# A change to a kernel

A Trainium2 kernel in Tile. Each change is traced through the code before it is run; then its result is given, and at the end why.

## The inputs

From the reference program:

~~~python
D_MODEL = 1024
BATCH = 1
SEQ = 1024
DEPTH = 2
GRID_W = 64
CTX_LEN = 256
N_MIXERS = 2
HEAD_DIM = 64
N_HEADS = D_MODEL // HEAD_DIM
A_KV_HEADS = 4
A_GROUPS = N_HEADS // A_KV_HEADS
A_WINDOW = 128
A_BLOCK = 128
A_INNER = N_HEADS * HEAD_DIM
A_KV_DIM = A_KV_HEADS * HEAD_DIM
A_IN_DIM = 2 * A_INNER + 2 * A_KV_DIM
B_KH_MAX = 8
B_KW = 16
B_QW = 16
B_REG_W = 2 * B_KW
B_INNER = N_HEADS * HEAD_DIM
B_IN_DIM = 4 * B_INNER
ROPE_BASE = 10000.0
LN_EPS = 1e-5
NEG_INF = -1e30
DEEPNORM_ALPHA = (2.0 * DEPTH) ** 0.25
DEEPNORM_BETA = (8.0 * DEPTH) ** -0.25
N_LAYERS_A = (DEPTH + 1) // 2
N_LAYERS_B = DEPTH // 2
kernel_name = "hybrid_window_gqa_neighbourhood_diffusion_trunk"
_drawn_inputs = setup_inputs
def setup_inputs(seed: int = 0) -> dict:
    key = jax.random.key(seed)
    ks = jax.random.split(key, 14)
    f32 = jnp.float32
    d = D_MODEL
    return {
        "x": jax.random.normal(ks[0], (BATCH, SEQ, d), f32),
        "c": jax.random.normal(ks[1], (BATCH, d), f32),
        "ctx": jax.random.normal(ks[2], (BATCH, CTX_LEN, d), f32),
        "c_ctx": jax.random.normal(ks[3], (d,), f32),
        "w_ada": jax.random.normal(ks[4], (DEPTH, d, 3 * d), f32) * d ** -0.5,
        "b_ada": 0.01 * jax.random.normal(ks[5], (DEPTH, 3 * d), f32),
        "ln_g": 1.0 + 0.05 * jax.random.normal(ks[6], (DEPTH, d), f32),
        "ln_b": 0.02 * jax.random.normal(ks[7], (DEPTH, d), f32),
        "a_w_in": jax.random.normal(ks[8], (N_LAYERS_A, d, A_IN_DIM), f32) * d ** -0.5,
        "a_w_out": jax.random.normal(ks[9], (N_LAYERS_A, A_INNER, d), f32) * (A_INNER ** -0.5 * DEEPNORM_BETA),
        "a_sink": 0.5 * jax.random.normal(ks[10], (N_LAYERS_A, N_HEADS), f32),
        "b_w_in": jax.random.normal(ks[11], (N_LAYERS_B, d, B_IN_DIM), f32) * d ** -0.5,
        "b_w_out": jax.random.normal(ks[12], (N_LAYERS_B, B_INNER, d), f32) * (B_INNER ** -0.5 * DEEPNORM_BETA),
        "b_rel_bias": 0.5 * jax.random.normal(ks[13], (N_LAYERS_B, N_HEADS, 2 * B_KH_MAX - 1, 2 * B_KW - 1), f32),
    }
def setup_inputs(seed=0):
    import zlib
    import numpy as np
    out = dict(_drawn_inputs(seed))
    spreads = {}
    factors = {'b_ada': 8.0, 'a_sink': 34.269, 'b_rel_bias': 4.999, 'ctx': 2.826}
    for name, (base, spread) in spreads.items():
        noise = np.random.default_rng([zlib.crc32(name.encode()), seed]).standard_normal(out[name].shape)
        drawn = base * np.exp(spread * noise) if base else spread * noise
        out[name] = __import__('jax').numpy.asarray(drawn.astype(out[name].dtype))
    for name, factor in factors.items():
        out[name] = (out[name] * factor).astype(out[name].dtype)
    return out
~~~

## The kernel

This version passes the check below. Parts that the changes do not touch are left out, as marked.

~~~python
import math
from contextlib import ExitStack, nullcontext
import ml_dtypes
import numpy as np
import concourse.bass as bass
import concourse.tile as tile
from concourse import bacc, mybir
from concourse.bass_utils import run_bass_kernel_spmd
F32 = mybir.dt.float32
F32R = mybir.dt.float32r
BF16 = mybir.dt.bfloat16
AF = mybir.ActivationFunctionType
ALU = mybir.AluOpType
PSUM = bass.MemoryType.PSUM
DRAM = bass.MemoryType.DRAM
P = 128
D = 1024
S = 1024
C = 256
T = S + C
NH = 16
KT = D // P
ALPHA = math.sqrt(2.0)
EPS = 1e-5
NEG = -1e30
SWAP = [(j + 16) % 32 for j in range(32)]
CHUNKS = ((0, 512), (512, 512), (1024, 256))
AHEAD_A, LIFT_A = 3, 80
AHEAD_B, LIFT_B = 3, 40
BARE_B = 108
GATED_LAST = 1 << 20
SEG = (7, 7, 7, 7, 7, 7, 6, 0)
def f32(ap):
    return ap.bitcast(F32)
class Split:
    def __init__(self, hi, lo):
        self.hi, self.lo = hi, lo
class Tokens:
    def __init__(self, pool, name):
        self.t = [
            [pool.tile([P, KT, n], F32R, tag=f"{x}{c}", bufs=1, name=f"{name}{x}{c}") for c, (_, n) in enumerate(CHUNKS)]
            for x in "hl"
        ]
    def at(self, kt, tok):
        c = min(tok.start // 512, 2)
        return [t[c][:, kt, tok.start - c * 512 : tok.stop - c * 512] for t in self.t]
class OutWeights:
    def __init__(self, pool, name):
        self.pool, self.name, self.t = pool, name, {}
    def half(self, nh):
        self.t[nh] = [self.pool.tile([P, KT, 512], F32R, tag=f"{x}{nh}", bufs=1, name=f"{self.name}{x}{nh}") for x in "hl"]
    def at(self, kt, sl):
        nh, c = sl.start // 512, sl.start // 512 * 512
        return [t[:, kt, sl.start - c : sl.stop - c] for t in self.t[nh]]
def build(tc, i, out):
    nc = tc.nc
    mm = nc.tensor.matmul
    dma = nc.sync.dma_start
    es = ExitStack()
    def pool(name, side="left", **kw):
        st = ExitStack()
        p = st.enter_context(tc.tile_pool(name=name, bufs=1, side=side, reuse_waits="tile", **kw))
        return p, st
    dr = es.enter_context(tc.tile_pool(name="dr", bufs=1, space=DRAM))
    ps = es.enter_context(tc.tile_pool(name="ps", bufs=1, space=PSUM))
    def psbig(name):
        return ps.tile([P, 1024], F32, tag="big", bufs=2, name=name)
    def psone(name):
        return ps.tile([P, 512], F32, tag="one", bufs=4, name=name)
    cp = es.enter_context(tc.tile_pool(name="cp", bufs=1, side="left"))
    cr, cr_st = pool("cr", "right")
    ident = cp.tile([P, P], F32, name="ident")
    cT = cp.tile([P, KT, 2], F32, name="cT")
    nc.scalar.dma_start(cT, i["cT"])
    bad = cp.tile([P, 64], F32, name="bad")[:, 0:52]
    sel = bad[:, 48:52]
    lnc = cp.tile([P, 2, KT], F32, name="lnc")
    half = cr.tile([P, 1], F32, name="half")
    nc.vector.memset(half, -0.5)
    dcol = cp.tile([P, 32, 2], F32, name="dcol")
    colA = cp.tile([P, 2, KT], F32, name="colA")
    colB = cp.tile([P, 2, KT], F32, name="colB")
    kdA = dr.tile([2, 256, T], F32, name="kdA")
    vdA = dr.tile([T, 4, P], F32, name="vdA")
    ogd = dr.tile([8, P, T], F32, name="ogdA")
    ogs = dr.tile([7, 2, P, S], F32, name="ogdB")
    zdd = dr.tile([S, D], F32, name="zdd")
    qdB = [dr.tile([2, P, S], F32, name=f"qdB{p}") for p in range(8)]
    kdB = [dr.tile([2, P, T], F32, name=f"kdB{p}") for p in range(8)]
    vdB = [dr.tile([T, 4, P], F32, name=f"vdB{q}") for q in range(4)]
    wp, wp_st = pool("wp", "left")
    def lift(n):
        return tc.high_priority(n) if n else nullcontext()
    def raw_tile(name):
        return wp.tile([P, 512], F32, tag="wraw", bufs=2, name=name)
    class Weights:
        def __init__(self, srcs):
            self.srcs = srcs
            self.raw, self.got = {}, {}
            self.nl = self.ns = 0
            self.cap = NA
        def load(self, upto):
            while self.nl < min(upto, self.cap):
                j = self.nl
                self.raw[j] = pp.tile([P, 512], F32, tag="wraw", bufs=4, name=f"wr{j}") if j < 8 else raw_tile(f"wr{j}")
                dma(self.raw[j], self.srcs[j])
                self.nl += 1
        def split(self, upto):
            while self.ns < min(upto, self.cap):
# ... lines 110 to 112 left out
                if j in VALUES:
                    t = pp.tile([P, 2, 512], F32R, tag="wada", bufs=10, name=f"wv{j}")
                    hi, lo = t[:, 0], t[:, 1]
                else:
                    hi = wp.tile([P, 512], F32R, tag="whi", bufs=4, name=f"wh{j}")
                    lo = wp.tile([P, 512], F32R, tag="wlo", bufs=4, name=f"wl{j}")
                nc.scalar.copy(hi, r)
                e = nc.vector if 0 < j < 8 or j >= NA and j % 2 else nc.gpsimd
                if j == 1:
                    self.second = lambda lo=lo, r=r, hi=hi: nc.vector.tensor_tensor(lo, r, f32(hi), ALU.subtract)
                else:
                    e.tensor_tensor(lo, r, f32(hi), ALU.subtract)
                self.got[j] = (hi, lo)
                self.ns += 1
    srcs, pos = [], {}
    def add_w(key, aps):
        pos[key] = len(srcs)
        srcs.extend(aps)
    KEYS, VALUES = (0, 1, 4, 5), (2, 3, 6, 7)
    for h in range(2):
        srcs.extend([i["wAk"][nt, h] for nt in range(2)] + [i["wAv"][2 * h + q] for q in range(2)])
    for p in range(8):
        add_w(("Aq", p), [i["wAq"][p, h] for h in range(2)])
        add_w(("Ag", p), [i["wAg"][p, h] for h in range(2)])
    NA = len(srcs)
    for p in range(8):
        add_w(("Bk", p), [i["wBk"][p, h] for h in range(2)])
        add_w(("Bq", p), [i["wBq"][p, h] for h in range(2)])
        if p % 2 == 0:
            add_w(("Bv", p // 2), [i["wBv"][p // 2, q] for q in range(4)])
        add_w(("Bg", p), [i["wBg"][p, h] for h in range(2)])
    w = Weights(srcs)
    def proj_pieces(j0, u, chunks, evac):
        pieces = []
        state = {}
        def piece(ci, t0, n, kq):
            def run():
                if ci == 0 and kq == 0:
                    w.split(j0 + 2)
                    w.split(j0 + 4)
                    w.load(j0 + 6)
                if kq == 0:
                    state["ps"] = psone(f"pj{j0}_{ci}")
                pt = state["ps"]
                for kt in (kq,):
                    hi, lo = w.got[j0 + kt // 4]
                    sl = slice((kt % 4) * P, (kt % 4 + 1) * P)
                    rh, rl = u.at(kt, slice(t0, t0 + n))
                    mm(pt[:, :n], hi[:, sl], rh, start=kt == 0, stop=False)
                    mm(pt[:, :n], hi[:, sl], rl, start=False, stop=False)
                    mm(pt[:, :n], lo[:, sl], rh, start=False, stop=kt == KT - 1)
                if kq == 7:
                    evac(pt, t0, n)
            return (3 * 0.425 * n, run)
        for ci, (t0, n) in enumerate(chunks):
            for kq in range(8):
                pieces.append(piece(ci, t0, n, kq))
        return pieces
    def vproj_pieces(j0, u, evac, b0=0):
        pieces = []
        state = {}
        def piece(b, t, kq):
            def run():
# ... lines 176 to 181 left out
                if t == 0 and kq == 0:
                    state[b] = psone(f"pv{j0}_{b}")
                pt = state[b][:, t * 256 : (t + 1) * 256]
                tok = slice((2 * b + t) * P, (2 * b + t + 1) * P)
                for kt in (2 * kq, 2 * kq + 1):
                    hi, lo = w.got[j0 + kt // 2 if j0 >= 0 else VALUES[kt // 2]]
                    sl = slice((kt % 2) * 256, (kt % 2 + 1) * 256)
                    lh, ll = u.at(kt, tok)
                    mm(pt, lh, hi[:, sl], start=kt == 0 and t == 0, stop=False)
                    mm(pt, lh, lo[:, sl], start=False, stop=False)
# ... lines 192 to 194 left out
            return (6 * 109, run)
        for bs in ((0, 1), (2,), (3,), (4,)) if b0 == 0 and j0 == pos["Bv", 0] else [(b,) for b in range(b0, 5)]:
            for kq in range(4):
                pieces += [piece(b, t, kq) for b in bs for t in range(2)]
        return pieces
    def st_tile(pl):
        return pl.tile([P, 2, 512], F32R, tag="st", bufs=2, name="st")
    def v_evac(pl, vd):
        def evac(pt, b):
            st = st_tile(pl)
            for t in range(2):
                v = st[:, t].rearrange("p (h l d) -> p h l d", h=4, l=2)
                src = pt[:, t * 256 : (t + 1) * 256].rearrange("p (h d) -> p h d", h=4)
                nc.scalar.activation(v[:, :, 0, :], src, AF.Copy, scale=0.5)
                nc.vector.scalar_tensor_tensor(v[:, :, 1, :], src, 0.5, f32(v[:, :, 0, :]), ALU.mult, ALU.subtract)
            t0 = 2 * b * P
            dma(vd[t0 : t0 + 2 * P].rearrange("(t p) h e -> p t (h e)", p=P), f32(st))
        return evac
    def g_evac(pl, g):
        def evac(pt, t0, n):
            th = pl.tile([P, 512], F32, tag="ra", bufs=1, name="th")
            nc.scalar.activation(th[:, :n], pt[:, :n], AF.Tanh, scale=0.5)
            nc.vector.scalar_tensor_tensor(
                g[:, t0 : t0 + n], th[:, :n], 1.0, pt[:, :n], ALU.add, ALU.mult
            )
        return evac
    def merge(att, fill, lead=0.0):
        ta = sum(a[0] for a in att) or 1.0
        tf = sum(f[0] for f in fill)
        ia = jf = 0
        ca = cf = 0.0
        while ia < len(att) or jf < len(fill):
            need = att[ia][2] if ia < len(att) and len(att[ia]) > 2 else 0
            if jf < len(fill) and (ia == len(att) or jf < need or cf - lead <= ca * (tf - lead) / ta):
                cf += fill[jf][0]
                fill[jf][1]()
                jf += 1
            else:
                ca += att[ia][0]
                att[ia][1]()
                ia += 1
    class Sub:
        pass
    def sm_first(pl, sc, width, bias, scale, init, name):
        s = Sub()
        s.w = width
        s.t = pl.tile([P, 656], F32, tag="s", bufs=3, name=f"s_{name}")
        st = pl.tile([P, 16], F32, tag="m", bufs=4, name=f"m_{name}")
        s.m, s.sum, s.rs = (st[:, x : x + 1] for x in range(3))
        outp, in1 = s.t[:, :width], bias
        if len(bias.shape) == 3:
            outp = outp.rearrange("p (a b) -> p a b", a=bias.shape[1])
            sc = sc.rearrange("p (a b) -> p a b", a=bias.shape[1])
        nc.vector.tensor_tensor_reduce(
            outp, sc, in1, scale, init if init is not None else 3e38, ALU.add, ALU.min, accum_out=s.m
        )
        n = width
        if init is not None:
            nc.gpsimd.tensor_copy(s.t[:, width : width + 1], init)
            n += 1
        nc.scalar.activation(s.t[:, :n], s.t[:, :n], AF.Exp, bias=s.m, scale=-1.0, accum_out=s.sum)
        return s
    def sm_second(s):
        nc.vector.reciprocal(s.rs, s.sum)
        nc.gpsimd.tensor_scalar(s.t[:, : s.w], s.t[:, : s.w], s.rs, 1.0, ALU.mult, ALU.mult)
    def sm_transpose(s, order, pt, hl, name):
        n = len(order)
        tp = psbig(f"T_{name}")
        for k, src in enumerate(order):
            nc.tensor.transpose(tp[:, k * P : (k + 1) * P], s.t[:, src * P : (src + 1) * P], ident)
        tv = tp[:, : n * P].rearrange("p (k q) -> p k q", k=n)
        a = name[0] == "A"
        with lift(20 if a else 0):
            nc.scalar.copy(pt.hi[:, :n, hl, :], tv)
        with lift(60 if a else 0):
            nc.vector.tensor_tensor(pt.lo[:, :n, hl, :], tv, f32(pt.hi[:, :n, hl, :]), ALU.subtract)
    def pt_tile(pl, name):
        return Split(
            pl.tile([P, 5, 2, P], F32R, tag="pth", bufs=2, name=f"pth_{name}"),
            pl.tile([P, 5, 2, P], F32R, tag="ptl", bufs=2, name=f"ptl_{name}"),
        )
    def wo_load(src, j):
        r = f32(wp.tile([P, 512], F32R, tag="whi" if j % 2 else "wlo", bufs=4, name=f"wor{j}"))
        dma(r, src[j % 8][:, HALVES[j // 8]])
        return r
    def wo_split(wo, r, j, engines):
        kt, sl = j % 8, HALVES[j // 8]
        if kt == 0:
            wo.half(j // 8)
        hi, lo = wo.at(kt, sl)
        nc.scalar.copy(hi, r)
        engines[j % len(engines)].tensor_tensor(lo, r, f32(hi), ALU.subtract)
    def wo_piece(wo, src, j):
        wo_split(wo, wo_load(src, j), j, (nc.gpsimd, nc.vector))
    def gate_rows(dst, src):
        pg = psbig("gate")
        for j in range(KT):
            nc.tensor.transpose(pg[:, j * P : (j + 1) * P], src[:, j : j + 1].to_broadcast([P, P]), ident)
        nc.scalar.copy(dst, pg)
    def og_load(b):
        rs = []
        for k0 in range(0, KT, 4):
            r = raw_tile("ogr").rearrange("p (k t) -> p k t", k=4)
            dma(r, ogd[k0 : k0 + 4, :, b * P : (b + 1) * P].rearrange("k p t -> p k t"))
            rs.append(r)
        return rs
    def ogs_load(b, alloc):
        o = []
        for k0 in range(0, KT - 1, 4):
            n = min(4, KT - 1 - k0)
            t = alloc(k0 // 4, n)
            for x in range(2):
                dma(f32(t[x]), ogs[k0 : k0 + n, x, :, b * P : (b + 1) * P].rearrange("k p t -> p k t"))
            o += [(t[0][:, k], t[1][:, k]) for k in range(n)]
        return o
    def og_home(pl, tag, bufs=1):
        t = pl.tile([P, 2, KT - 1, P], F32R, tag=tag, bufs=bufs, name="og")
        return lambda k, n: [t[:, x, 4 * k : 4 * k + n] for x in range(2)]
    def og_spare(k, n):
        return [
            wp.tile([P, 512], F32R, tag=x, bufs=4, name="og")[:, : n * P].rearrange("p (k t) -> p k t", k=n)
            for x in ("whi", "wlo")
        ]
    def og_split(pl, rs, tag):
        t = pl.tile([P, 2, KT, P], F32R, tag=tag, bufs=1, name="og")
        k0 = 0
        for r in rs:
            ks = slice(k0, k0 + r.shape[1])
            nc.scalar.copy(t[:, 0, ks], r)
            nc.vector.tensor_tensor(t[:, 1, ks], r, f32(t[:, 0, ks]), ALU.subtract)
            k0 = ks.stop
        return [(t[:, 0, k], t[:, 1, k]) for k in range(k0)]
    def og_small(rs):
        o = []
        for r in rs:
            n = r.shape[1]
            h, l = (
                wp.tile([P, 512], F32R, tag=x, bufs=4, name="og")[:, : n * P].rearrange("p (k t) -> p k t", k=n)
                for x in ("whi", "wlo")
            )
            nc.scalar.copy(h, r)
            nc.vector.tensor_tensor(l, r, f32(h), ALU.subtract)
            o += [(h[:, k], l[:, k]) for k in range(n)]
        return o
    HALVES = (slice(0, 512), slice(512, 1024))
    def part_of(y, sl):
        if len(y) == 3 and sl.start == 768:
            return y[2][:, : sl.stop - sl.start]
        nh, c = sl.start // 512, sl.start // 512 * 512
        return y[nh][:, sl.start - c : sl.stop - c]
    def out_part(y, sl, o, w, kts):
        yy = part_of(y, sl)
        for kt in kts:
            h, l = o[kt]
            wh, wl = w.at(kt, sl)
            mm(yy, h, wh, start=kt == 0, stop=False)
            mm(yy, h, wl, start=False, stop=False)
            mm(yy, l, wh, start=False, stop=kt == KT - 1)
    def ln_stats(pl, st):
        mv = pl.tile([P, 2], F32, tag="mv", bufs=2, name="mv")
        rs = pl.tile([P, 2], F32, tag="rsd", bufs=2, name="rsd")
        nc.vector.bn_aggr(mv, st)
        nc.vector.tensor_scalar(rs[:, 0:1], mv[:, 1:2], EPS, None, ALU.add)
        nc.gpsimd.tensor_tensor(rs[:, 1:2], rs[:, 0:1], half, ALU.pow)
        return mv, rs
    up, up_st = pool("uA", "left")
    uA = Tokens(up, "uA")
    ap_, ap_st = pool("apool", "right")
    pp, pp_st = pool("p0", "right")
    th0 = pp.tile([P, KT, 2], F32, name="th0")
    sil = pp.tile([P, KT, 32], F32, name="sil")
    nc.gpsimd.memset(sil, 0.0)
    zero = pp.tile([P, 512], BF16, name="zero")
    nc.vector.memset(zero, 0.0)
    def warm(out, n):
        for _ in range(n):
            mm(out, zero[:, 0:P], zero, start=True, stop=True)
    warm(psone("warm"), 12)
    nc.scalar.activation(th0, cT, AF.Tanh, scale=0.5)
    nc.vector.scalar_tensor_tensor(th0, th0, 1.0, cT, ALU.add, ALU.mult)
    nc.vector.tensor_scalar(sil[:, :, 0:2], th0, 0.5, None, ALU.mult)
    cos = ap_.tile([P, S], F32, name="cos")
    sin = ap_.tile([P, S], F32, name="sin")
    msk = ap_.tile([P, 1152], BF16, name="msk")
    nsk = ap_.tile([P, NH], F32, name="nsk")
    adc = pp.tile([P, KT, 2, 2], F32, name="adc")
    def rope_evac(store, pl, bufs):
        def evac(pt, t0, n):
            if t0 >= S:
                store(pt[:, :n], t0, n)
                return
            a = pl.tile([P, 512], F32, tag="ra", bufs=bufs, name="ra")
            b = pl.tile([P, 512], F32, tag="rb", bufs=bufs, name="rb")
            nc.vector.stream_shuffle(b, pt, SWAP)
            nc.vector.tensor_tensor(a, pt, cos[:, t0 : t0 + n], ALU.mult)
            nc.gpsimd.tensor_tensor(b, b, sin[:, t0 : t0 + n], ALU.mult)
            nc.vector.tensor_tensor(a, a, b, ALU.add)
            store(a, t0, n)
        return evac
    def k_store(nt):
        def store(src, t0, n):
            st = st_tile(pp)
            nc.scalar.copy(st[:, 0, :n], src)
            nc.vector.tensor_tensor(st[:, 1, :n], src, f32(st[:, 0, :n]), ALU.subtract)
            dma(kdA[:, nt * P : (nt + 1) * P, t0 : t0 + n].rearrange("l p t -> p l t"), f32(st[:, :, :n]))
        return store
# ... lines 401 to 404 left out
    def mod_load(kt, upto):
        wada[kt] = [pp.tile([P, 4, 2 * P], F32, tag="wada", bufs=10, name="wada") for _ in range(2)]
        for hf in range(2):
            dma(wada[kt][hf], i["wadaC"][kt, hf])
        if kt == 0:
            dma(bad, i["bada"])
            nc.vector.tensor_scalar(bad[:, 8:16], bad[:, 8:16], 1.0, None, ALU.add)
        w.load(upto)
        raws[kt] = pp.tile([P, T], F32, tag="hraw", bufs=4, name="hraw")
        dma(raws[kt], i["hT"][:, kt, :])
    def mod_rows(kt):
        ws = wada.pop(kt)
        burst = kt > 0
        for n, hf in enumerate((1, 0) if burst else (0, 1)):
            for r in range(2):
                for x in range(2):
                    for kh in range(2):
# ... lines 422 to 425 left out
                        )
                        if kt == 1 or burst and n + r + x + kh:
                            tc.keep_in_program_order(ins)
        rows[kt] = pp.tile([P, P], F32, tag="rows", bufs=2, name="rows")
# ... lines 430 to 432 left out
    def mod(kt):
        pa = kc[:, 768 + 4 * kt : 772 + 4 * kt]
        mm(pa, rows.pop(kt), sel, start=True, stop=True)
        ins = nc.vector.tensor_tensor(
            adc[:, kt],
            pa.rearrange("p (x v) -> p x v", x=2),
            bad[:, kt : kt + 9 : 8].unsqueeze(2).to_broadcast([P, 2, 2]),
            ALU.add,
        )
        if kt == 2:
            tc.keep_in_program_order(ins)
    def u_make(kt):
        r = raws.pop(kt)
        for c, (t0, n) in enumerate(CHUNKS):
            v, tok = c // 2, slice(t0, t0 + n)
            x = r[:, tok]
            sc, sh = adc[:, kt, 1, v : v + 1], adc[:, kt, 0, v : v + 1]
            if c == 0 and kt:
                nc.scalar.activation(x, x, AF.Identity, bias=sh, scale=sc)
            elif c == 2 and not kt:
                nc.gpsimd.tensor_scalar(x, x, sc, sh, ALU.mult, ALU.add)
            else:
                nc.vector.tensor_scalar(x, x, sc, sh, ALU.mult, ALU.add)
            if c == 1 and kt == 0:
                tc.keep_in_program_order(w.second())
            hi, lo = uA.at(kt, tok)
            nc.scalar.copy(hi, x)
            nc.vector.tensor_tensor(lo, x, f32(hi), ALU.subtract)
    def k_mm(kt, which=slice(None), fixed=False):
        ps = []
        for c, (t0, n) in enumerate(CHUNKS):
            for nt in range(2):
                hi, lo = w.got[KEYS[2 * (kt // 4) + nt]]
                sl = slice((kt % 4) * P, (kt % 4 + 1) * P)
                rh, rl = uA.at(kt, slice(t0, t0 + n))
                pt = kps[c, nt] if c < 2 else kc[:, nt * C : nt * C + C]
                ps.append((pt, hi[:, sl], rh, dict(start=kt == 0 and (c < 2 or nt == 0), stop=False)))
                ps.append((pt, lo[:, sl], rh, dict(start=False, stop=False)))
                ps.append((pt, hi[:, sl], rl, dict(start=False, stop=kt == KT - 1 and (c < 2 or nt == 1))))
        for p in ps[which]:
            ins = mm(*p[:3], **p[3])
            if fixed:
                tc.keep_in_program_order(ins)
    def v_mm(kt):
        hi, lo = w.got[VALUES[kt // 2]]
        sl = slice((kt % 2) * 256, (kt % 2 + 1) * 256)
        for t in range(4):
            lh, ll = uA.at(kt, slice(t * P, (t + 1) * P))
            pt = vps[:, t * 256 : (t + 1) * 256]
            mm(pt, lh, hi[:, sl], start=kt == 0 and t % 2 == 0, stop=False)
            mm(pt, lh, lo[:, sl], start=False, stop=False)
            mm(pt, ll, hi[:, sl], start=False, stop=kt == KT - 1 and t % 2 == 1)
# ... lines 485 to 515 left out
    dma(nsk, i["sink"])
    nc.vector.tensor_scalar(nsk, nsk, -1.0, None, ALU.mult)
    dma(msk, i["maskA"])
    dhalf = cp.tile([P, 24, 2], F32, name="dhalf")
    gh, sums = [], []
    def dot_sum():
        if sums:
            t, acc = sums.pop()
            tc.keep_in_program_order(nc.scalar.activation(t, t, AF.Copy, scale=0.5, accum_out=acc))
    def dot_half(h, j):
        def run():
            dot_sum()
            if j == 0:
                gh.clear()
                for v in range(2):
                    t = px.tile([P, 512], F32, tag=f"gh{v}", bufs=1, name="gh")
                    dma(t, bass.AP(i["cr"].tensor, v * D + h * 512, [[0, P], [1, 512]]))
                    th = px.tile([P, 512], F32, tag="gw", bufs=2, name="gth")
                    nc.scalar.activation(th, t, AF.Tanh, scale=0.5)
                    nc.vector.scalar_tensor_tensor(t, th, 1.0, t, ALU.add, ALU.mult)
                    gh.append(t)
            acc = dhalf if h else dcol
            t = px.tile([P, 512], F32, tag="gw", bufs=2, name="gw")
            dma(t, i["wadaT"][j, :, h * 512 : (h + 1) * 512])
            o = ap_.tile([P, 512], F32, tag="ra", bufs=1, name="gj")
            nc.vector.tensor_tensor_reduce(o, t, gh[0], 0.5, 0.0, ALU.mult, ALU.add, accum_out=acc[:, j, 0:1])
            nc.gpsimd.tensor_tensor(t, t, gh[1], ALU.mult)
            sums.append((t, acc[:, j, 1:2]))
        return (0.0, run, 0)
    def dots_end():
        dot_sum()
        for v in range(2):
            d = dcol[:, 0:24, v]
            nc.vector.tensor_tensor(d, d, dhalf[:, 0:24, v], ALU.add)
            nc.vector.tensor_tensor(d, d, bad[:, 16:40], ALU.add)
            shift, scale = dcol[:, 8:16, v], dcol[:, 16:24, v]
            nc.vector.scalar_tensor_tensor(colA[:, v, :], scale, 1.0, lnc[:, 0, :], ALU.add, ALU.mult)
            nc.vector.scalar_tensor_tensor(colB[:, v, :], scale, 1.0, lnc[:, 1, :], ALU.add, ALU.mult)
            nc.vector.tensor_tensor(colB[:, v, :], colB[:, v, :], shift, ALU.add)
    dots = [dot_half(h, j) for h in range(2) for j in range(24)]
    evs = []
    for c, (t0, n) in enumerate(CHUNKS):
        for nt in range(2):
            pt = kps[c, nt] if c < 2 else kc[:, nt * C : nt * C + C]
            evs.append((1.0, lambda nt=nt, pt=pt, t0=t0, n=n: rope_evac(k_store(nt), pp, 2)(pt, t0, n)))
    merge(evs, [])
    for b in range(2):
        v_evac(pp, vdA)(vps[:, b * 512 : (b + 1) * 512], b)
    merge([], vproj_pieces(-1, uA, v_evac(pp, vdA), 2))
    pp_st.close()
    pq, pq_st = pool("attA", "right")
    qA, gA, kA, vA = {}, {}, {}, {}
    def q_store(p):
        def store(src, t0, n):
            if t0 == 0:
                for h in range(2):
                    qA[2 * p + h] = pq.tile([P, T], F32R, tag="qA", bufs=4, name=f"qA{2 * p + h}")
            for h in range(2):
                q = qA[2 * p + h]
                a = slice(h * 64, h * 64 + 64)
                b = slice(64 - h * 64, 128 - h * 64)
                nc.scalar.copy(q[a, t0 : t0 + n], src[a])
                nc.vector.tensor_tensor(q[b, t0 : t0 + n], src[a], f32(q[a, t0 : t0 + n]), ALU.subtract)
        return store
    def qprojA(p):
        return proj_pieces(pos["Aq", p], uA, CHUNKS, rope_evac(q_store(p), ap_, 1))
    def gprojA(p):
        def gev(pt, t0, n):
            if t0 == 0:
                gA[p] = pq.tile([P, T], F32, tag="gA", bufs=2, name=f"gA{p}")
            g_evac(ap_, gA[p])(pt, t0, n)
        return proj_pieces(pos["Ag", p], uA, CHUNKS, gev)
    def k_load(kv, l):
        k = pq.tile([P, T], F32R, tag="kA", bufs=3, name=f"kA{kv}_{l}")
        for x in range(2):
            dma(f32(k[x * 64 : x * 64 + 64]), kdA[l, kv * 64 : kv * 64 + 64, :])
        kA[kv, l] = k
    def v_loadA(kv):
        v = pq.tile([P, 10, P], F32R, tag="vA", bufs=2, name=f"vA{kv}")
        dma(f32(v), vdA[:, kv, :].rearrange("(t p) e -> p t e", p=P))
        vA[kv] = v
    subsA = [(p, b, h) for p in range(8) for b in range(10) for h in range(2)]
    stA, ptA, pvA = {}, {}, {}
    def tilesA(b):
        if b >= 8:
            return [8, 9]
        return list(range(max(0, b - 1), min(8, b + 2))) + [8, 9]
    def qkA(k):
        p, b, h = subsA[k]
        q = qA[2 * p + h]
        sc = psbig(f"S_A{k}")
        ql = q[:, b * P : (b + 1) * P]
        n = len(tilesA(b)) * P - 256
        for l in range(2):
            kk = kA[p // 2, l]
            if n:
                t0 = tilesA(b)[0] * P
                mm(sc[:, 512 - n : 512], ql, kk[:, t0 : t0 + n], start=l == 0, stop=l == 1)
            mm(sc[:, 512:768], ql, kk[:, S:T], start=l == 0, stop=l == 1)
        if b == 0:
            m = msk[:, 128:640]
        elif b == 7:
            m = msk[:, 640:1152]
        elif b >= 8:
            m = msk[:, 384:640]
        else:
# ... lines 622 to 625 left out
    def trA(k):
        p, b, h = subsA[k]
        if h == 0:
            ptA[p, b] = pt_tile(px, f"A{k}")
        s = stA.pop(k)
        sm_transpose(s, list(range(s.w // P)), ptA[p, b], h, f"A{k}")
    def pvA_fn(p, b, part):
        if b % 2 == 0 and part == 0:
            pvA[p] = psone(f"pvA{p}_{b}")
        o = pvA[p][:, (b % 2) * 256 : (b % 2) * 256 + 256]
        tl = tilesA(b)
        pt = ptA[p, b]
        for k, t in enumerate(tl):
            x = (pt.lo if part else pt.hi)[:, k].rearrange("p h q -> p (h q)")
            mm(o, vA[p // 2][:, t, :], x, start=k == 0 and not part, stop=part == 1 and k == len(tl) - 1)
        if not part:
            return
        del ptA[p, b]
        if b % 2 == 1:
            tmp = px.tile([P, 2, P], F32, tag="otmp", bufs=1, name="otmp")
            pv = pvA[p].rearrange("p (b h q) -> p b h q", b=2, h=2)
            heads = [(h, slice(h * 64, h * 64 + 64)) for h in range(2)]
            for h, hs in heads:
                nc.scalar.copy(tmp[hs], pv[64:128, :, h, :])
            for h, hs in heads:
                nc.vector.tensor_tensor(tmp[hs], pv[0:64, :, h, :], tmp[hs], ALU.add)
            tok = slice((b - 1) * P, (b + 1) * P)
            g = gA[p][:, tok]
            nc.gpsimd.tensor_tensor(g, tmp.rearrange("p b q -> p (b q)"), g, ALU.mult)
            if p == 7:
                dma(ogd[p][:, tok], g)
            elif b == 9:
                dma(ogd[p], gA[p])
    def att_steps(subs, qk, st, tr, pv, last_of_unit, costs, need, ahead, rise, split=False):
        seq = []
        n = len(subs)
        for k in range(-ahead, n + 2 + split):
            row = []
            def t_piece(k=k):
                if k + 1 < n:
                    with lift(rise(k)):
                        sm_second(st[k + 1])
                if k >= 0:
                    tr(k)
            def s_piece(k=k):
                qk(k + ahead)
            def v_piece(k=k):
                pv(k - 2)
            def v_first(k=k):
                pv(k - 2, 0)
            def v_second(k=k):
                pv(k - 3, 1)
            if -1 <= k < n:
                row.append((costs[0] if k >= 0 else 0.0, t_piece, 0))
            if k + ahead < n:
                row.append((costs[1], s_piece, 0))
            if split and 0 <= k - 2 < n and last_of_unit(k - 2):
                row.append((costs[2] / 2, v_first, 0))
            elif split and k - 3 >= 0 and last_of_unit(k - 3):
                row.append((costs[2] / 2, v_second, need(k - 3, k + ahead)))
            elif not split and k - 2 >= 0 and last_of_unit(k - 2):
                row.append((costs[2], v_piece, need(k - 2, k + ahead)))
            seq.append(row)
        return seq
    G7_AT = (8, 24, 40)
    def needA(k, kq):
        p, b, _ = subsA[k]
        if b % 2 == 0 or p != min(kq // 20, 7):
            return 0
        c = (b >= 4) + (b >= 8)
        return G7_AT[c] if p == 7 else 8 * (c + 1)
    rowsA = att_steps(
        subsA, qkA, stA, trA, lambda k, x: pvA_fn(*subsA[k][:2], x), lambda k: subsA[k][2] == 1,
        (545, 545, 1090), needA, AHEAD_A, lambda k: LIFT_A, True,
    )
    k_load(0, 0)
    k_load(0, 1)
    v_loadA(0)
    merge([], qprojA(0))
    px, px_st = pool("attA2", "right")
    for p in range(8):
        att = [x for row in rowsA[p * 20 : (p + 1) * 20] for x in row]
        if p % 2 == 0 and p:
            k_load(p // 2, 1)
        if p % 2 == 1 and p < 7:
            att.insert(20, (0.0, lambda p=p: k_load(p // 2 + 1, 0), 0))
            att.insert(24, (0.0, lambda p=p: v_loadA(p // 2 + 1), 0))
        if p < 7:
            n = len(att)
            for g in range(SEG[p]):
                att.insert(3 + g * (n // SEG[p] + 1), dots.pop(0))
            if not dots:
                att.append((0.0, dots_end, 0))
            merge(att, gprojA(p) + qprojA(p + 1), lead=0.0)
        else:
            att += [x for row in rowsA[8 * 20 :] for x in row]
            g7, fill = gprojA(7), []
            woA = OutWeights(up, "woA")
            for n, piece in enumerate(g7):
                fill.append(piece)
                if n >= 8:
                    fill.append((200.0, lambda j=n - 8: wo_piece(woA, i["wAo"], j)))
            assert len(fill) == G7_AT[2]
            oA0, yA0, zA0 = [], [], []
            def og_first():
                oA0.extend(og_small(og_load(0)))
                yA0.extend(psone(f"yA0_{nh}") for nh in range(2))
                for sl, x in zip(HALVES, ("whi", "wlo")):
                    zA0.append(f32(wp.tile([P, 512], F32R, tag=x, bufs=4, name="zA0")))
                    dma(zA0[-1], i["htok"][0][:, sl])
            fill.append((0.0, og_first))
            for n in range(2 * KT):
                fill.append((300.0, lambda n=n: out_part(yA0, HALVES[n // KT], oA0, woA, (n % KT,))))
            gts = up.tile([P, 2, D], F32, tag="l2", bufs=1, name="gates")
            att.insert(-8, (0.0, lambda: gate_rows(gts[:, 0], dcol[:, 0:8, 0]), 0))
            merge(att[:-6], fill, lead=1500.0)
            gate_rows(gts[:, 1], dcol[:, 0:8, 1])
            raw = og_load(1)
            merge(att[-6:], [])
    px_st.close()
    pq_st.close()
# ... lines 747 to 749 left out
    oa, oa_st = pool("outA", "right")
    w.cap = len(srcs)
    w.split(NA + 4)
    def u_from(b, zn):
        v = 1 if b >= 8 else 0
        tok = slice(b * P, (b + 1) * P)
        for hf in range(2):
            ks = slice(4 * hf, 4 * hf + 4)
            ut = oa.tile([P, 4, P], F32, tag="ut", bufs=1, name="ut")
# ... lines 759 to 762 left out
            for k in range(4):
                kt = 4 * hf + k
                src, dst = tp[:, k * P : (k + 1) * P], ut[:, k, :]
                if b < 8:
                    src = src.rearrange("p (r j c) -> p j r c", r=2, c=8)
                    dst = dst.rearrange("p (j r c) -> p j r c", r=2, c=8)
                nc.vector.tensor_scalar(dst, src, colA[:, v, kt : kt + 1], colB[:, v, kt : kt + 1], ALU.mult, ALU.add)
            for c in range(2) if b < 8 else (2,):
                if b < 8:
# ... lines 772 to 775 left out
                else:
                    src = ut
                    hi, lo = uB.at(ks, tok)
                nc.scalar.copy(hi, src)
                nc.gpsimd.tensor_tensor(lo, src, f32(hi), ALU.subtract)
    pend = None
    for b in range(10):
        z = oa.tile([P, D], F32, tag="z", bufs=2, name="z")
# ... lines 784 to 798 left out
        for sl, yy, x in zip(HALVES, yh, zA0) if b == 0 else ((slice(0, D), y, z),):
            nc.vector.tensor_tensor(yy, yy, g[:, sl], ALU.mult)
            nc.vector.scalar_tensor_tensor(z[:, sl], x, ALPHA, yy, ALU.mult, ALU.add)
        st = oa.tile([P, 2, 6], F32, tag="stat", bufs=2, name="stat")
        for nh in range(2):
            nc.vector.bn_stats(st[:, nh, :], z[:, HALVES[nh]])
        mv, rs = ln_stats(oa, st)
        nc.vector.scalar_tensor_tensor(rs[:, 0:1], mv[:, 0:1], -1.0, rs[:, 1:2], ALU.mult, ALU.mult)
        nc.scalar.activation(z, z, AF.Identity, bias=rs[:, 0:1], scale=rs[:, 1:2])
        if b < 8:
            dma(zdd[b * P : (b + 1) * P, :], z)
        pend = (b, z)
    def k_evac(dst, pl):
        def evac(pt, t0, n):
            st = st_tile(pl[-1])
            nc.scalar.activation(st[:, 0, :n], pt[:, :n], AF.Copy, scale=0.125)
            nc.vector.scalar_tensor_tensor(st[:, 1, :n], pt[:, :n], 0.125, f32(st[:, 0, :n]), ALU.mult, ALU.subtract)
            dma(dst[:, :, t0 : t0 + n].rearrange("l p t -> p l t"), f32(st[:, :, :n]))
        return evac
    def q_evac(dst, pl):
        def evac(pt, t0, n):
            st = st_tile(pl[-1])
            nc.scalar.copy(st[:, 0, :n], pt[:, :n])
            nc.vector.tensor_tensor(st[:, 1, :n], pt[:, :n], f32(st[:, 0, :n]), ALU.subtract)
            dma(dst[:, :, t0 : t0 + n].rearrange("l p t -> p l t"), f32(st[:, :, :n]))
        return evac
    evp = [oa]
    k0 = proj_pieces(pos["Bk", 0], uB, CHUNKS, k_evac(kdB[0], evp))
    q0 = proj_pieces(pos["Bq", 0], uB, CHUNKS[:2], q_evac(qdB[0], evp))
    for _, f in k0[:16]:
        f()
# ... lines 830 to 836 left out
    mskB = bp.tile([P, 2, 384], BF16, name="mskB")
    dma(mskB, i["maskB"])
    bias = [bp.tile([P, 2, 640], F32, name=f"bias{n}") for n in range(2)]
    for t in bias:
        nc.gpsimd.memset(t[:, :, 384:640], 0.0)
    gB = {}
    def gprojB(p):
        def gev(pt, t0, n):
            if t0 == 0:
                gB[p] = bp.tile([P, S], F32, tag="gB", bufs=2, name=f"gB{p}")
            g_evac(bp, gB[p])(pt, t0, n)
        return proj_pieces(pos["Bg", p], uB, CHUNKS[:2], gev)
    def kqvB(p):
        if p == 0:
            r = q0[8:] + k0[16:]
        else:
            r = proj_pieces(pos["Bk", p], uB, CHUNKS, k_evac(kdB[p], evp))
            r += proj_pieces(pos["Bq", p], uB, CHUNKS[:2], q_evac(qdB[p], evp))
        if p % 2 == 0:
            r += vproj_pieces(pos["Bv", p // 2], uB, v_evac(bp, vdB[p // 2]))
        return r
    qB, kB, vB, eB = {}, {}, {}, {}
    def head_load(h):
        p, a = h // 2, h % 2
        q = bp.tile([P, S], F32R, tag="qB", bufs=2, name=f"qB{h}")
# ... lines 862 to 864 left out
        for l in range(2):
            k = bp.tile([P, T], F32R, tag=f"kB{l}", bufs=2, name=f"kB{h}_{l}")
# ... lines 867 to 869 left out
        v = bp.tile([P, 10, P], F32R, tag="vB", bufs=2, name=f"vB{h}")
        dma(f32(v), vdB[h // 4][:, h % 4, :].rearrange("(t p) e -> p t e", p=P))
        vB[h] = v
    def e_load(h):
        e = bp.tile([P, 16, 31], F32, tag="er", bufs=2, name=f"er{h}")
        dma(e.rearrange("p a b -> p (a b)"), bass.AP(i["rel"].tensor, h * 32 * 31, [[31, 16], [1, 8], [1, 16 * 31]]))
        eB[h] = e
    def rev(a, n):
        return slice(a, a - n if a >= n else None, -1)
    def bias_make(h):
        e = eB.pop(h)
        for x in range(2):
            for d in range(3):
                ds = slice(d * P, (d + 1) * P)
                nc.vector.tensor_tensor(
                    bias[h % 2][:, x, ds].rearrange("p (a b) -> p a b", b=8),
                    e[:, rev(15, 16), rev(23 - 8 * d, 8)],
                    mskB[:, x, ds].rearrange("p (a b) -> p a b", b=8),
                    ALU.add,
                )
    subsB = [(h, jp, r) for h in range(NH) for jp in range(4) for r in range(2)]
# ... lines 891 to 897 left out
        t0, t1 = max(j - 1, 0) * P, min(j + 2, 8) * P
# ... lines 899 to 908 left out
    def trB(k):
        h, jp, r = subsB[k]
        if r == 0:
            t = bp.tile([P, 2, 5, 2, P], F32R, tag="pt", bufs=2, name=f"pt_B{k}")
            ptB[h, jp] = Split(t[:, 1], t[:, 0])
            bothB[h, jp] = t
        s = stB.pop(k)
        j = 2 * jp + r
        order = [0, 1, 2, 3] if j == 0 else [2, 3, 0, 1] if j == 7 else [1, 2, 3, 4, 0] if r == 0 else [0, 1, 3, 4, 2]
        sm_transpose(s, order, ptB[h, jp], r, f"B{k}")
    later = []
    def pvB_fn(h, jp):
# ... lines 921 to 923 left out
        pt, both = ptB.pop((h, jp)), bothB.pop((h, jp))
        v = vB[h]
        ov = o.rearrange("p (r x q) -> p r x q", r=2, x=2)
        own = [(r, v[:, t, :]) for r, t in ((0, 2 * jp - 1), (1, 2 * jp + 2)) if 0 <= t < 8]
        side = h < 14 and len(own) == 2
        if side:
            for r, vt in own:
                mm(ov[:, r], vt, both[:, :, 4, r, :], start=r == 0, stop=False)
        for k, t in enumerate((2 * jp, 2 * jp + 1, 8, 9)):
            for n, x in enumerate((pt.hi, pt.lo)):
                mm(ov[:, :, 1], v[:, t, :], x[:, k], start=not side and k + n == 0, stop=k == 3 and n == 1)
                if not side and k == 0:
                    for r, vt in own:
                        mm(ov[:, r, 1], vt, x[:, 4, r, :], start=False, stop=False)
        p, a = h // 2, h % 2
        hs = slice(a * 64, a * 64 + 64)
        tmp = bp.tile([P, 2, P], F32, tag="otmp", bufs=1, name="otmp")
        ins = nc.scalar.copy(tmp[hs], ov[64:128, :, 1])
        if h >= 14:
            tc.keep_in_program_order(ins)
        for x in range(0 if side else 1, 2):
            nc.vector.tensor_tensor(tmp[hs], ov[0:64, :, x], tmp[hs], ALU.add)
        g = gB[p][hs, 2 * jp * P : 2 * (jp + 1) * P]
        nc.gpsimd.tensor_tensor(g, tmp[hs].rearrange("p r q -> p (r q)"), g, ALU.mult)
        if p == 7 and a == 1:
            later.append(lambda: for_last(slice(2 * jp * P, 2 * (jp + 1) * P)))
        elif a == 1 and jp % 2:
            toks = [slice((jp - 1) * 256, (jp + 1) * 256)] if p < 6 else [slice(x * 256, x * 256 + 256) for x in (jp - 1, jp)]
            later.extend(lambda tok=tok: gated_parts(p, tok) for tok in toks)
    def gated_parts(p, tok):
        st = st_tile(bp)
        st = st[:, :, 0 : tok.stop - tok.start]
        nc.scalar.copy(st[:, 0], gB[p][:, tok])
        nc.vector.tensor_tensor(st[:, 1], gB[p][:, tok], f32(st[:, 0]), ALU.subtract)
        dma(ogs[p][:, :, tok].rearrange("x p t -> p x t"), f32(st))
    def for_last(tok):
        nc.scalar.copy(o7[:, 0, tok], gB[7][:, tok])
        e = nc.gpsimd if tok.stop < S else nc.vector
        e.tensor_tensor(o7[:, 1, tok], gB[7][:, tok], f32(o7[:, 0, tok]), ALU.subtract)
# ... lines 963 to 965 left out
    def woB_loads(js, homes):
        js = list(js)
        for home in homes:
            t = f32(home())
            for c in range(t.shape[1] // 512):
                j = js.pop(0)
                worB[j] = t[:, c * 512 : c * 512 + 512]
                dma(worB[j], i["wBo"][j % KT][:, HALVES[j // KT]])
    def woB_split(j):
        if j % KT == 0:
            woB.half(j // KT)
        r = worB.pop(j)
        hi, lo = woB.at(j % KT, HALVES[j // KT])
        nc.scalar.copy(hi, r)
        nc.vector.tensor_tensor(lo, r, f32(hi), ALU.subtract)
    def wide_home():
        return bp.tile([P, D], F32, tag="gsil", bufs=1, name="worB")
    def raw_home():
        return raw_tile("worB")
    def small_home(x):
        return lambda: wp.tile([P, 512], F32R, tag=x, bufs=4, name="worB")
    def q_home():
        return bp.tile([P, S], F32R, tag="qB", bufs=2, name="worB")
    def k_home():
        return bp.tile([P, T], F32R, tag="kB0", bufs=2, name="worB")
# ... lines 991 to 1006 left out
    def start_B():
        head_load(0)
# ... lines 1009 to 1011 left out
    gsil = bp.tile([P, D], F32, tag="gsil", bufs=1, name="gsil")
    gwB = {}
    def gate_load(j, x):
        gwB[j, x] = bp.tile([P, 512], F32, tag="gwB", bufs=1, name=f"gwB{j}_{x}")
        if j < 0:
            if x == 0:
                dma(gsil, bass.AP(i["cr"].tensor, 0, [[0, P], [1, D]]))
        else:
            dma(gwB[j, x], i["wadaT"][24 + j][:, HALVES[x]])
    def gate_dot(j, x):
        t = gwB.pop((j, x))
        g, acc = gsil[:, HALVES[x]], dcol[:, 24 + j, 0:1]
        if j < 0:
            nc.scalar.activation(t, g, AF.Tanh, scale=0.5)
            nc.vector.scalar_tensor_tensor(g, t, 1.0, g, ALU.add, ALU.mult)
            return
        nc.vector.tensor_tensor_reduce(t, t, g, 0.5, acc if x else 0.0, ALU.mult, ALU.add, accum_out=acc)
        if j == KT - 1 and x:
            nc.vector.tensor_tensor(dcol[:, 24:32, 0], dcol[:, 24:32, 0], bad[:, 40:48], ALU.add)
# ... lines 1031 to 1052 left out
    def grid_rows(t, b):
        return t.rearrange("(r c) d -> r c d", c=64)[:, 8 * b : 8 * b + 8, :]
    o7 = ub.tile([P, 2, S], F32R, tag="h2", bufs=1, name="o7")
    y0, o0, y1, o1 = [], [], [], []
    def og_first():
        o0.extend(ogs_load(0, og_home(ub, "l2")))
        y0.append(psone("yB0_0"))
    def og_next():
        o1.extend(ogs_load(1, og_spare))
        y1.append(psone("yB1_0"))
    def y_first(y, o, kt, nh):
        out_part(y, HALVES[nh], o, woB, (kt,))
    def need7(x):
        return x if len(x) < 3 else (x[0], x[1], len(fill7) if x[2] == GATED_LAST else 0)
    att = [need7(x) for x in attB[last:]]
    fill = []
# ... lines 1069 to 1076 left out
        fill.append((680.0, lambda y=y, o=o, kt=n % (KT - 1): y_first(y, o, kt, 0)))
# ... lines 1078 to 1094 left out
    for j in range(4):
        t = ob.tile([P, D], F32, name=f"vec{j}")
# ... lines 1097 to 1101 left out
    for b in range(8):
        x = ob.tile([P, D], F32, tag="x", bufs=3, name="x")
        dma(x, grid_rows(zdd, b))
        tok = slice(b * P, (b + 1) * P)
# ... lines 1106 to 1115 left out
        if b == 0:
            g1 = ob.tile([P, D], F32, name="g1")
            gate_rows(g1, dcol[:, 24:32, 0])
        z = ob.tile([P, D], F32, tag="z", bufs=3, name="z")
        st = ob.tile([P, 3, 6], F32, tag="stat", bufs=2, name="stat")
# ... lines 1121 to 1137 left out
def halves(w):
    n = w.shape[1] // P
    return np.ascontiguousarray(w.reshape(2, 4, P, n, P).transpose(3, 0, 2, 1, 4)).reshape(n, 2, P, 512)
def quarters(w):
    n = w.shape[1] // 256
    return np.ascontiguousarray(w.reshape(4, 2, P, n, 256).transpose(3, 0, 2, 1, 4)).reshape(n, 4, P, 512)
# ... lines 1144 to 1149 left out
        pos = (t // 64 if e < 32 else t % 64).astype(np.float32)
# ... lines 1151 to 1170 left out
def kernel(x, c, ctx, c_ctx, w_ada, b_ada, ln_g, ln_b, a_w_in, a_w_out, a_sink, b_w_in, b_w_out, b_rel_bias):
# ... lines 1172 to 1178 left out
    sel = np.kron(np.eye(2, dtype=np.float32), np.tile(np.eye(32, 2, dtype=np.float32), (2, 1)))
# ... lines 1180 to 1210 left out
    ins = {
        k: nc.dram_tensor(f"in_{k}", a.shape, mybir.dt.from_np(a.dtype), kind="ExternalInput").ap() for k, a in arrays.items()
    }
    o = nc.dram_tensor("out_h", (S, D), F32, kind="ExternalOutput").ap()
# ... lines 1215 to 1219 left out
~~~

## The check

Each version is built for the chip and then run in the instruction-level simulator with its race detector on. The run must end, and the outputs must be finite and agree with the reference within bounds. A version can fail by a data race, a semaphore race, a deadlock, NaN or inf, wrong values, a read of memory that it has not written, or a refusal by the build. The simulator fills memory that was never written with NaN and refuses most reads of bytes that still belong to an earlier tile. Tile gives a tile its slot at its first write; tiles of one tag take their slots in the order in which the code first writes them, while other ready work may be reordered; a deadlock over slots is found when the kernel is built.

## Change 1, to the kernel above

~~~diff
--- before.py
+++ after.py
@@ -131,9 +131,11 @@
     KEYS, VALUES = (0, 1, 4, 5), (2, 3, 6, 7)
     for h in range(2):
         srcs.extend([i["wAk"][nt, h] for nt in range(2)] + [i["wAv"][2 * h + q] for q in range(2)])
-    for p in range(8):
-        add_w(("Aq", p), [i["wAq"][p, h] for h in range(2)])
-        add_w(("Ag", p), [i["wAg"][p, h] for h in range(2)])
+    for p in range(9):
+        if p < 8:
+            add_w(("Aq", p), [i["wAq"][p, h] for h in range(2)])
+        if p:
+            add_w(("Ag", p - 1), [i["wAg"][p - 1, h] for h in range(2)])
     NA = len(srcs)
     for p in range(8):
         add_w(("Bk", p), [i["wBk"][p, h] for h in range(2)])
@@ -225,7 +227,8 @@
         ca = cf = 0.0
         while ia < len(att) or jf < len(fill):
             need = att[ia][2] if ia < len(att) and len(att[ia]) > 2 else 0
-            if jf < len(fill) and (ia == len(att) or jf < need or cf - lead <= ca * (tf - lead) / ta):
+            free = jf < len(fill) and (ia == len(att) or len(fill[jf]) < 3 or fill[jf][2]())
+            if free and (ia == len(att) or jf < need or cf - lead <= ca * (tf - lead) / ta):
                 cf += fill[jf][0]
                 fill[jf][1]()
                 jf += 1
@@ -580,6 +583,19 @@
     def qprojA(p):
         return proj_pieces(pos["Aq", p], uA, CHUNKS, rope_evac(q_store(p), ap_, 1))
     def gprojA(p):
+        def gate(pt, t0, n):
+            th = ap_.tile([P, 512], F32, tag="ra", bufs=1, name="th")
+            nc.scalar.activation(th[:, :n], pt[:, :n], AF.Tanh, scale=0.5)
+            nc.vector.scalar_tensor_tensor(th[:, :n], th[:, :n], 1.0, pt[:, :n], ALU.add, ALU.mult)
+            g = gA[p][:, t0 : t0 + n]
+            nc.gpsimd.tensor_tensor(g, g, th[:, :n], ALU.mult)
+            if t0 >= S:
+                dma(ogd[p], gA[p])
+        if p < 7:
+            pieces = proj_pieces(pos["Ag", p], uA, CHUNKS, gate)
+            for c, b in enumerate((3, 7, 9)):
+                pieces[8 * c + 7] += (lambda b=b: (p, b) in summed,)
+            return pieces
         def gev(pt, t0, n):
             if t0 == 0:
                 gA[p] = pq.tile([P, T], F32, tag="gA", bufs=2, name=f"gA{p}")
@@ -596,6 +612,7 @@
         vA[kv] = v
     subsA = [(p, b, h) for p in range(8) for b in range(10) for h in range(2)]
     stA, ptA, pvA = {}, {}, {}
+    summed = set()
     def tilesA(b):
         if b >= 8:
             return [8, 9]
@@ -647,15 +664,17 @@
             heads = [(h, slice(h * 64, h * 64 + 64)) for h in range(2)]
             for h, hs in heads:
                 nc.scalar.copy(tmp[hs], pv[64:128, :, h, :])
+            tok = slice((b - 1) * P, (b + 1) * P)
+            if p < 7 and b == 1:
+                gA[p] = pq.tile([P, T], F32, tag="gA", bufs=2, name=f"gA{p}")
+            g = gA[p][:, tok]
+            to = tmp if p == 7 else g.rearrange("p (b q) -> p b q", b=2)
             for h, hs in heads:
-                nc.vector.tensor_tensor(tmp[hs], pv[0:64, :, h, :], tmp[hs], ALU.add)
-            tok = slice((b - 1) * P, (b + 1) * P)
-            g = gA[p][:, tok]
-            nc.gpsimd.tensor_tensor(g, tmp.rearrange("p b q -> p (b q)"), g, ALU.mult)
+                nc.vector.tensor_tensor(to[hs], pv[0:64, :, h, :], tmp[hs], ALU.add)
+            summed.add((p, b))
             if p == 7:
+                nc.gpsimd.tensor_tensor(g, tmp.rearrange("p b q -> p (b q)"), g, ALU.mult)
                 dma(ogd[p][:, tok], g)
-            elif b == 9:
-                dma(ogd[p], gA[p])
     def att_steps(subs, qk, st, tr, pv, last_of_unit, costs, need, ahead, rise, split=False):
         seq = []
         n = len(subs)
@@ -687,13 +706,12 @@
                 row.append((costs[2], v_piece, need(k - 2, k + ahead)))
             seq.append(row)
         return seq
-    G7_AT = (8, 24, 40)
+    G7_AT = (20, 36, 52)
     def needA(k, kq):
         p, b, _ = subsA[k]
         if b % 2 == 0 or p != min(kq // 20, 7):
             return 0
-        c = (b >= 4) + (b >= 8)
-        return G7_AT[c] if p == 7 else 8 * (c + 1)
+        return G7_AT[(b >= 4) + (b >= 8)] if p == 7 else 0
     rowsA = att_steps(
         subsA, qkA, stA, trA, lambda k, x: pvA_fn(*subsA[k][:2], x), lambda k: subsA[k][2] == 1,
         (545, 545, 1090), needA, AHEAD_A, lambda k: LIFT_A, True,
@@ -703,6 +721,7 @@
     v_loadA(0)
     merge([], qprojA(0))
     px, px_st = pool("attA2", "right")
+    rest = []
     for p in range(8):
         att = [x for row in rowsA[p * 20 : (p + 1) * 20] for x in row]
         if p % 2 == 0 and p:
@@ -716,10 +735,12 @@
                 att.insert(3 + g * (n // SEG[p] + 1), dots.pop(0))
             if not dots:
                 att.append((0.0, dots_end, 0))
-            merge(att, gprojA(p) + qprojA(p + 1), lead=0.0)
+            g = gprojA(p)
+            merge(att, rest + qprojA(p + 1) + g[:12], lead=0.0)
+            rest = g[12:]
         else:
             att += [x for row in rowsA[8 * 20 :] for x in row]
-            g7, fill = gprojA(7), []
+            g7, fill = gprojA(7), rest
             woA = OutWeights(up, "woA")
             for n, piece in enumerate(g7):
                 fill.append(piece)
~~~

### Trace

1. Hunks in order.
   - Weight list: Aq p is followed by Ag p-1. Tags whi, wlo, wraw.
   - `merge`: an optional third fill element is called as a condition.
   - `gprojA`: for p < 7 the gate multiplies into gA[p] and stores to `ogd[p]`. Tags ra, gA, one.
   - `summed`: a host-side set.
   - `pvA_fn`: for p < 7 the head sums go into gA[p], which is allocated at b == 1.
   - `G7_AT` becomes (20, 36, 52), and `needA` is 0 for p < 7.
   - Driver: for p < 7 each fill is `rest + qprojA(p + 1) + g[:12]`.

2. Weight indices.
   - The first eight sources are the A keys and values. Aq0 is 8,9; Aq1 10,11; Ag0 12,13; Aq2 14,15; Ag1 16,17. At the end, Aq7 is 34,35; Ag6 36,37; Ag7 38,39.
   - The total is 8 + 32 = 40, so NA and every B index are unchanged.
   - Use order is qproj(0), then for p = 0 qproj(1) and the start of Ag0. For p = 1 it is the rest of Ag0, qproj(2), the start of Ag1. First pieces therefore come in index order, which `w.split(j0 + 2)`, `w.split(j0 + 4)`, `w.load(j0 + 6)` need.

3. Does a split take a slot whose weight is still needed?
   - whi and wlo have four slots. At Aq2 (j0 = 14), `split(18)` makes 16,17 beside 14,15 and displaces 12,13. Those are Ag0, whose last 12 pieces (`rest`) were emitted before Aq2.
   - At Ag0 (j0 = 12), 14,15 displace 10,11, and Aq1 is finished.
   - At Ag6 (j0 = 36), 38,39 displace 34,35, and Aq7 is done. Ag7 asks for `split(42)`, which `min(upto, self.cap)` holds at 40.
   - wraw holds only the next pair. Lines inside `split` are left out; the call arguments suffice for this order.

4. p = 7 weights and the output-weight pieces.
   - fill starts as g6's remaining 12 pieces, so Ag6 ends at index 12. The wo pieces start at g7 piece 8. They can take the slots of 36,37 and then recycle them, because `wo_split` reads each raw tile at once. They never require 38,39 early, so there is no slot cycle.

5. The assertion and the needs.
   - 12 rest + 8 first pieces = 20. Sixteen more pieces, each with a wo piece, give 16 per chunk: 36, then 52. `assert len(fill) == G7_AT[2]` holds.
   - Index 20 is just after g7's first evacuation, 36 after the second, 52 after the third. Units b = 1,3 need 20, b = 5,7 need 36, b = 9 needs 52. This matches tokens 0:512, 512:1024, 1024:1280.
   - The b = 9 second part lies in `att[-6:]`, merged after all the fill.

6. Can the gate read sums not yet written?
   - Piece 7 carries (p,3), piece 15 (p,7), piece 23 (p,9).
   - A row has k = index - 3, and v_second of sub k-3 runs in row k. Unit b = 3 is sub 20p+7, row k = 20p+10, index 13 of merge p. Unit b = 7 is sub 20p+15, row 20p+18, index 1 of merge p+1. Unit b = 9 is row 20p+22, index 5 of merge p+1.
   - Pieces 15 and 23 are `g[12:]` and belong to merge p+1, so each condition turns true within its own merge.
   - The override `ia == len(att)` comes only after the attention list is spent, when the flag is already set. Unit 1 precedes unit 3 and 5 precedes 7, so one flag covers both halves of a chunk.
   - `summed.add((p, b))` follows the adds that write g. Every column of gA[p] therefore has a writer earlier in the trace, and Tile turns that into a wait.

7. Can a blocked condition make `merge` spin, or skip a need?
   - When `free` is false the else branch runs an attention step. With attention spent, `free` is true while fill remains. Each trip advances one list.
   - A skipped need matters only at p = 7. There the conditions (6,7) and (6,9) are met by rows 1 and 5. The first need, b = 1, is in row k = 146, index 9. By then the gated pieces are open and `jf < need` forces the fill up to 20. gA[7] exists before `gA[p][:, tok]`.

8. Third elements elsewhere: an integer would fail when called.
   - `proj_pieces` and `vproj_pieces` return pairs. The p = 7 fill appends pairs, as does the printed B fill entry with 680.0. `dots` have an integer third element but go into att. Some B fill lines are left out and are not guessed at.

9. gA slots, two.
   - gA[p] is first written at index 9 of merge p. gA[p-1] may still be live, while gA[p-2] was stored by `dma(ogd[p], gA[p])` in merge p-1, before that write. gA[7] starts after gA[6]'s store was traced. No slot waits on a later instruction.

10. PSUM tag one, four slots.
    - A gated projection chunk keeps one tile open, across the merge boundary for chunk 1. A pv pair takes one more, as (p,b) ends before the next even b starts. At p = 7 yA0 adds two. The count stays within four, and the awaited pv sums do not depend on the held tile.

11. Tag ra, one slot.
    - th now lives until the GpSimd multiply. That multiply needs only g, whose adds were traced earlier. The following rope or dot tile waits for it, and nothing in the multiply waits for them.

12. Operands.
    - `tensor_tensor(g, g, th[:, :n], ALU.mult)` on GpSimd is all SBUF. The Trainium skill forbids it PSUM, and pt is read only by ScalarE and VectorE.
    - The vector add takes one PSUM input and one SBUF input, and writes a [64, 2, 128] view of g. Both heads fill both partition halves.
    - The product is the same (tanh+1)·pt times the sum, so values do not move.

13. qA, four slots.
    - qproj(p+1) replaces the pair of p-1. Its last read is qkA of sub 20p-1 in row k = 20p-4, in merge p-1. The new pair is first read in row 0 of merge p+1. Part of `qkA` is left out, but its q read is printed.

14. `og_first` reads `ogd` for block 0. Does (7,1) come first?
    - The rest costs about 5222, g7 13056, wo 3200, outputs 4800: tf is about 26278. `og_first` sits at 21478, so (21478-1500)/(26278-1500) is about 0.81 of the attention. Unit b = 1 is at about 0.4. ogd[6] was stored at fill index 11. All eight writers precede the load.

15. Weighing. No printed line yields a fault. The riskiest new access is the gate multiply reading gA[p], closed by `(p, b) in summed` together with the row counts of step 6. The remaining doubt is an unseen fill entry with an integer third element. The forecast is a pass.

Verdict before the run: it passes the check (chance of passing: 90 in 100).

### Result

The version passed the check. It also gave the right result on a Trainium2 chip.

## Why change 1 passed

A near version read memory that it had not written, or went out of bounds:

~~~text
RuntimeError: Attempt to read data for sbuf tensor gA0_1404 (id: 172) accessed memory that's potentially conflicting with
  - st_968 (line 203, 
~~~

From that version to this one:

~~~diff
--- before.py
+++ after.py
@@ -707,5 +707,5 @@
             seq.append(row)
         return seq
-    G7_AT = (16, 32, 48)
+    G7_AT = (20, 36, 52)
     def needA(k, kq):
         p, b, _ = subsA[k]
@@ -737,6 +737,6 @@
                 att.append((0.0, dots_end, 0))
             g = gprojA(p)
-            merge(att, rest + qprojA(p + 1) + g[:16], lead=0.0)
-            rest = g[16:]
+            merge(att, rest + qprojA(p + 1) + g[:12], lead=0.0)
+            rest = g[12:]
         else:
             att += [x for row in rowsA[8 * 20 :] for x in row]
~~~

The riskiest access is `nc.gpsimd.tensor_tensor(g, g, th[:, :n], ALU.mult)`, which reads head sums in gA[p]. For columns 512:1024 the last sums come from unit b = 7, sub 20p+15, added in row 20p+18, index 1 of merge p+1.

Merge p therefore never sets `(p, 7) in summed`. The condition on piece 15 cannot help there: once attention is spent, `ia == len(att)` makes `free` true regardless. What keeps it right is `g[:12]` with `rest = g[12:]`: piece 15 is traced in merge p+1, whose attention list sets the flag before it runs out.

The near version kept `g[:16]` in merge p. Piece 15 was forced out at the end of merge 0, after the sums of unit 5 (row 14, still in merge 0) but before those of unit 7, so columns 768:1024 had no writer yet. The message names a read of `gA0_1404` over bytes of `st_968`, an earlier tile. It does not name the reading instruction; likely it is that multiply at t0 = 512. The rule comes from the code (trace order, and the override in `merge`) and from the message: a read traced before its writer gets no wait on it.

The passing version ran clean in the simulator and, separately, gave the right result on the chip.

The trace in hindsight. Step 6 decided it: pieces 15 and 23 "belong to merge p+1, so each condition turns true within its own merge", and it saw that `ia == len(att)` overrides the condition. Rows 20p+10, 20p+18 and 20p+22 recount correctly.

One figure is off. Step 14 puts unit b = 1 "at about 0.4"; 29 of the 63 costed attention pieces in `att[:-6]` precede its second part, so 0.46. That is still below the 0.81 of `og_first`, and the conclusion stands.

Steps 3 and 13 rest partly on left-out lines of `split` and `qkA`, and step 8 left unseen fill entries open. The pass settles those doubts for this version.

To carry over. When a fill list is cut across merges and a piece waits on a host-side flag that list exhaustion overrides, find the merge whose attention rows set the flag and check that the piece is traced there or later.
